# A change to a kernel

A Trainium2 kernel in raw Bass. Each change is traced through the code before it is run; then its result is given, and at the end why.

## The inputs

From the reference program:

~~~python
D_MODEL = 1024
BATCH = 1
SEQ = 1024
DEPTH = 2
DEC_BATCH = 8
DEC_SEQ = 1
PAST_LEN = 1024
PAGE_SIZE = 128
N_A = DEPTH // 2
N_B = DEPTH - N_A
M_HEADS = 4
M_DK = 128
M_DV = 256
M_CHUNK = 64
M_IN = 2 * M_HEADS * M_DK + 2 * M_HEADS * M_DV + 2 * M_HEADS
D_FF = 2816
CONV_W = 3
MLA_HEADS = 16
Q_LORA = 384
KV_LORA = 256
QK_NOPE = 64
QK_ROPE = 32
V_HEAD = 64
ROPE_THETA = 10000.0
Q_BLOCK = 128
ATT_SCALE = (QK_NOPE + QK_ROPE) ** -0.5
EPS = 1e-6
kernel_name = 'yoco_mlstm_mla_convffn_adaln_step'
~~~

The reference program's inputs, by name, type and shape:

~~~text
x_prompt: float32 [1, 1024, 1024]
x_sample: float32 [8, 1, 1024]
state_mlstm_C: float32 [1, 8, 4, 128, 256]
state_mlstm_n: float32 [1, 8, 4, 128]
state_mlstm_m: float32 [1, 8, 4]
state_conv: float32 [2, 8, 2, 2816]
cache_ckv: float32 [80, 128, 256]
cache_kpe: float32 [80, 128, 32]
page_table: int32 [8, 8]
c_prompt: float32 [1, 1024]
c_sample: float32 [8, 1024]
g_norm1: float32 [2, 1024]
g_norm2: float32 [2, 1024]
w_ada: float32 [2, 1024, 6144]
b_ada: float32 [2, 6144]
w_up: float32 [2, 1024, 5632]
w_conv: float32 [2, 3, 2816]
b_conv: float32 [2, 2816]
w_down: float32 [2, 2816, 1024]
w_m_in: float32 [1, 1024, 3080]
b_m_gates: float32 [1, 8]
g_m_head: float32 [1, 4, 256]
w_m_out: float32 [1, 1024, 1024]
g_kv_in: float32 [1024]
w_ada_kv: float32 [1024, 2048]
b_ada_kv: float32 [2048]
w_dkv: float32 [1024, 288]
g_kv: float32 [256]
w_uk: float32 [256, 16, 64]
w_uv: float32 [256, 16, 64]
w_dq: float32 [1, 1024, 384]
g_q: float32 [1, 384]
w_uq: float32 [1, 384, 1536]
w_o: float32 [1, 1024, 1024]
g_final: float32 [1024]
~~~

## The kernel

This version passes the check below. Parts that the changes do not touch are left out, as marked.

~~~python
from contextlib import ExitStack, contextmanager
import concourse.bass as bass
from concourse import mybir
F32 = mybir.dt.float32
F32R = mybir.dt.float32r
I32 = mybir.dt.int32
ALU = mybir.AluOpType
ACT = mybir.ActivationFunctionType
AX = mybir.AxisListType
P = 128
D = 1024
KT = D // P
SEQ = 1024
NS = 8
NT = SEQ + NS
CH = NT // 3
NC9 = NS + 1
HEADS = 4
DV = 256
NCK = SEQ // P
# ... lines 21 to 42 left out
T_HEAD, TPH = 3, 22
T_COLS = T_HEAD + 2
T_N1 = T_HEAD + HEADS * TPH
# ... lines 46 to 129 left out
def program(nc, t, ctx):
# ... lines 131 to 134 left out
    def slot(T):
        s = 3 * (T % 2)
        return ps[:, s:s + 3, 0:CH]
    def flat(T, n, off=0):
        o = 1536 * (T % 2) + off
        return psf[:, o:o + n]
# ... lines 141 to 166 left out
    ident = R("ident", [P, P])
    ones = R("ones", [P, P])
# ... lines 169 to 183 left out
    hs = R("h_tokens", [P, NCK, DV + 1])
# ... lines 185 to 197 left out
    sd, sh, sq2 = R("s_den", [P, 2, NS]), R("s_h", [P, 2, NS]), R("s_sq", [P, 2, NS])
# ... lines 199 to 214 left out
    M = dict(hnh=hnh_m, hnl=hnl_m, qT=nbuf_m[:, 0:NT], kT=nbuf_m[:, NT:2 * NT],
             vT=nbuf_m[:, 2 * NT:4 * NT].rearrange("p (j n) -> p j n", j=2),
             of=nbuf_m[:, 0:2 * NT].rearrange("p (j n) -> p j n", j=2),
             so=nbuf_m[:, 2 * NT:4 * NT].rearrange("p (j n) -> p j n", j=2),
             dm=dm, p=p_, wk=wk, qw=qw, oh=oh, ol=ol, hs=hs, va=va, bc=bc, cs=cs, caug=caug, ns=ns_,
             bs=bs, cols=cols, colh=colh, cmask=cmask, kiw=kiw, prod=prod, vs=vs, sd=sd, sh=sh,
             sq2=sq2, sv=sv, hv=hv, hd=hd, gh=gh, ghl=ghl, bg=bg, m0=m0, mp=mp, g=g_, li=li, lf=lf,
# ... lines 222 to 357 left out
    w_head = sem("w_head")
# ... lines 359 to 364 left out
    full = sem("full")
# ... lines 366 to 383 left out
    samp_dve = sem("samp_dve")
# ... lines 385 to 442 left out
    free = [sem("free0"), sem("free1")]
    kv_loaded = [[sem(f"kv_loaded{b}{s}") for s in range(GS)] for b in range(2)]
    A = Steps(nc.scalar, act_step)
    def fl(eng, T, i=0, tper=0):
        eng.wait_ge(full, T + 1 + i * tper)
    def ev(eng, T, i=0, tper=0):
        eng.wait_ge(free[T % 2], T // 2 + 1 + i * (tper // 2))
    def take(T, i=0, tper=0):
        if not (isinstance(i, int) and T // 2 + i * (tper // 2) == 0):
            nc.tensor.wait_ge(free[T % 2], T // 2 + i * (tper // 2))
# ... lines 453 to 458 left out
    def split_unit(u, i, per, free_fill, tper, n=KT):
        pool, s = nc.gpsimd, ring(u + per)
        pool.wait_ge(w_loaded[u % 2], (u // 2 + 1) * 16 + i * (per // 2 * 16))
        if free_fill is not None:
            fl(pool, free_fill, i, tper)
        for k in range(0, n, 2):
            ins = pool.tensor_tensor(hi[s][:, k:k + 2, :], raw[u % 2][:, k:k + 2, :],
                                     ones[:, :].unsqueeze(1).to_broadcast([P, 2, P]), ALU.mult)
# ... lines 467 to 489 left out
    def pe_ada_unit(a, bank, w):
        for k in range(2):
            kt = 2 * a + k
            q = 32 * (kt % 4)
            mm = nc.tensor.matmul(ps[q:q + 32, bank, :], sc[:, kt * NC9:kt * NC9 + 32],
                                  w[:, 4 * k:4 * k + 4, :].rearrange("p q c -> p (q c)"),
                                  start=(kt < 4), stop=(kt >= 4))
# ... lines 497 to 529 left out
    def pe_up(u, i, per, T, tper, xh, xl, wait_k=None, part_used=None, between=None):
        pe, s = nc.tensor, ring(u + per)
        pe.wait_ge(w_split, u + 1 + i * per)
        take(T, i, tper)
        for kt in range(KT):
            if wait_k is not None:
                pe.wait_ge(hn_ready, wait_k + kt)
            mm = products(lambda c: slot(T)[:, c, :], hi[s][:, kt, :], lo[s][:, kt, :],
                          xh[:, kt, :], xl[:, kt, :], THIRDS, kt == 0, kt == KT - 1)
            if part_used is not None and kt < KT - 1:
                mm.then_inc(part_used, 1)
            if between is not None and kt < KT - 1:
                between(kt)
        mm.then_inc(full, 1)
    def pe_up_two(u, T, xh, xl, wait_k, samples=0):
        pe, s = nc.tensor, (ring(u), ring(u + 1))
        pe.wait_ge(w_split, u + 2)
        for g in range(2):
            take(T + g)
        for kt in range(KT):
            pe.wait_ge(hn_ready, wait_k + max(kt, samples))
            for g in range(2):
                mm = products(lambda c: slot(T + g)[:, c, :], hi[s[g]][:, kt, :], lo[s[g]][:, kt, :],
                              xh[:, kt, :], xl[:, kt, :], THIRDS, kt == 0, kt == KT - 1)
                if kt == KT - 1:
                    mm.then_inc(full, 1)
    def pe_down(us, i, per, T, tper, tiles, tile_ready=None):
        nc.tensor.wait_ge(w_split, us[-1] + 1 + i * per)
        for m in range(KT):
            take(T + m, i, tper)
            for j, (u, (xh, xl)) in enumerate(zip(us, tiles)):
                if m == 0 and tile_ready is not None:
                    tile_ready(j)
                mm = products(lambda c: slot(T + m)[:, c, :], hi[ring(u + per)][:, m, :],
                              lo[ring(u + per)][:, m, :], xh, xl, THIRDS, j == 0, j == len(us) - 1)
            mm.then_inc(full, 1)
    def dve_add_down(T, i, tper, gate, tmp):
        dve = nc.vector
        for m in range(KT):
            fl(dve, T + m, i, tper)
            g = mod[:, gate + m, 0:1]
            v = slot(T + m)
# ... lines 572 to 577 left out
            dve.tensor_tensor(tmp[:, m, :], v[:, 2, SEQ - 2 * CH:CH], mod[:, gate + m, 1:NC9],
                              ALU.mult).then_inc(free[(T + m) % 2], 1)
# ... lines 580 to 582 left out
    def act_squares(n, x_final, B):
        act = nc.scalar
        for k in range(KT):
            x_final(k)
            used = 6 * n + (0 if k < 2 else max(1, k - 2))
            if used:
                act.wait_ge(sq_used, used)
# ... lines 590 to 615 left out
    def pe_total_prompt(n, T, B):
        pe = nc.tensor
        pe.wait_ge(sq_used, 6 * n + 6)
        take(T)
        for a, b in SUMS[:2]:
            pe.matmul(flat(T, b - a, a), ones[:, :], B["acc"][:, a:b], start=True, stop=False)
        pe.wait_ge(sq_ready, 9 * n + 8)
        for a, b in SUMS[:2]:
            pe.matmul(flat(T, b - a, a), ones[:, :], B["sq"][1][:, a:b], start=False, stop=True)
    def pe_total_samples(r, T, B):
        pe = nc.tensor
        pe.wait_ge(ss_ready, r + 1)
        pe.matmul(flat(T, NS, SEQ), ones[:, :], B["acc"][:, SEQ:NT], start=True, stop=True)\
          .then_inc(full, 1)
    def act_rstd(T, width, dst):
        act = nc.scalar
        A.link(act.activation(ln_now[:, :], ones[:, 0:1], ACT.Ln))
        fl(act, T)
        A.link(act.activation(dst, flat(T, NT), ACT.Ln, scale=1.0 / width, bias=eps[:, 0:1]))
        act.activation(dst, dst, ACT.Exp, scale=-0.5).then_inc(free[T % 2], 1)
    def dve_norm_out(n, T, gain, scale_tile, shift_tile, B, S, used=None, keep=False, between=None):
# ... lines 637 to 643 left out
        for k in range(KT + 1):
# ... lines 645 to 649 left out
            if k == (1 if used is None else 4):
# ... lines 651 to 655 left out
                if used is not None:
                    fl(dve, used)
# ... lines 658 to 666 left out
    def act_norm_out(n, shift_tile, B, used=None):
        act = nc.scalar
        for k in range(KT):
            if used is not None and k < KT - 1:
                act.wait_ge(hn_used, k + 1)
            elif used is not None:
                fl(act, used)
            act.wait_ge(xr_ready, 8 * n + k + 1)
            if k >= 2:
                act.wait_ge(hn_ready, 9 * n + k - (used is not None and k <= 4))
# ... lines 677 to 684 left out
    def sp_ffn(U, ada, l, F):
# ... lines 686 to 693 left out
        fl(nc.sync, (T_N1, T_N3)[l])
# ... lines 695 to 717 left out
    def pe_ffn(n, U, T, F, ada):
# ... lines 719 to 733 left out
        def down(i, per, tper, U2, T2):
            pe.wait_ge(h_ready, base + 2 * i)
            pe_down([U2, U2 + 1], i, per, T2, tper, [(hh[:, f, :], hl[:, f, :]) for f in range(2)])
# ... lines 737 to 749 left out
    def conv_tile(S_dve, F, f, i, T, tper, hbase):
# ... lines 751 to 769 left out
        fl(dve, T + 1, i, tper)
        dve.wait_ge(sil_ready, hbase + 2 * i + f + 1)
        dve.tensor_tensor(ht[:, f, :].rearrange("p (c n) -> p c n", n=CH),
                          si[:, :].rearrange("p (c n) -> p c n", n=CH), slot(T + 1),
                          ALU.mult).then_inc(free[(T + 1) % 2], 1)
# ... lines 775 to 778 left out
    def dve_ffn(S, n, layer, T, F, gate, ada):
# ... lines 780 to 783 left out
        def round_(i, tper, T2, first):
            S.done(dve.tensor_copy(F["cwl"][:, :, :], F["cw"][:, bass.ds(2 * i, 2), :]))
            S.link(dve.tensor_copy(F["cbl"][:, :, :, :], F["cb"][:, bass.ds(2 * i, 2), :, :]))
            conv_tile(S, F, 0, i, T2, tper, hbase)
            if ada is not None and first:
                dve_ada_rows(ada, 6)
            if not first:
                dve_add_down(T2 + 2, i, tper, gate, F["tmp"])
# ... lines 792 to 794 left out
            conv_tile(S, F, 1, i, T2 + (2 if first else 10), tper, hbase)
# ... lines 796 to 799 left out
            elif ada is not None:
# ... lines 801 to 810 left out
    def act_ffn(n, layer, T, F):
        act = nc.scalar
        hbase = 22 * layer
        def tile(f, i, T2, tper, first):
            if not first:
                act.wait_ge(cv_ready, hbase + 2 * i + f - 1)
            elif layer:
# ... lines 818 to 820 left out
            fl(act, T2, i, tper)
            act.activation(F["aext"][:, f, 2:].rearrange("p (c n) -> p c n", n=CH), slot(T2), ACT.Copy)\
               .then_inc(free[T2 % 2], 1)
            act.wait_ge(cv_ready, hbase + 2 * i + f + 1)
            act.activation(F["sil"][:, :], F["cv"][:, :], ACT.Silu).then_inc(sil_ready, 1)
            ev(act, T2 + 1, i, tper)
            if not first:
                fl(act, T + 13 - 12, i, 12)
            act.activation(F["hh"][:, f, :], F["htmp"][:, f, :], ACT.Copy).then_inc(hh_ready, 1)
        for f in range(2):
            tile(f, 0, T + 2 * f, 0, True)
        with act.Fori(1, 11) as i:
            for f in range(2):
                tile(f, i, T + 4 + 10 * f - 12, 12, False)
    def head_fill(h):
        if isinstance(h, int) and h == 0:
            return lambda k: T_HEAD + k - (k < 3)
        return lambda k: T_HEAD + k
    def sp_mlstm(M):
        sp = nc.sync
        rows, bc, bs = M["rows"], M["bc"], M["bs"]
        for k in range(4):
            load_unit(U_HEAD + k)
            if k:
                for a in range(2):
                    load_ada(4 * G_HEAD + 2 * (k - 1) + a)
        sp.wait_ge(rows_ready, 1)
        sp.dma_start(t["row_scratch"], rows[:, :, :]).then_inc(scratch, 16)
        sp.dma_start(t["m_prompt"], M["m"][:, SEQ - 1:SEQ]).then_inc(out_done, 16)
        sp.dma_start(t["m_sample"], M["m"][:, SEQ:NT]).then_inc(out_done, 16)
        sp.wait_ge(scratch, 16)
        sp.wait_ge(out_done, 32)
        def head_loads(h):
            rs = t["row_scratch"][bass.ds(h, 1)]
            sp.dma_start(bc[:, :, :], rs[:, 0:2, :].to_broadcast([P, 2, NT])).then_inc(head_loaded, 16)
            sp.dma_start(bs[:, :], rs[:, 2, SEQ:NT].to_broadcast([P, NS])).then_inc(head_loaded, 16)
            sp.dma_start(M["cs"][:, :, :], t["state_C"][bass.ds(h, 1)].rearrange("h b d v -> d (h b) v"))\
              .then_inc(head_loaded, 16)
            sp.dma_start(M["ns"][:, :], t["state_n"][bass.ds(h, 1)].rearrange("h d b -> d (h b)"))\
              .then_inc(head_loaded, 16)
        def head_outs(h):
            sp.dma_start(t["C_prompt"][bass.ds(h, 1)].rearrange("h d v -> d (h v)"), M["caug"][:, 0:DV])\
              .then_inc(head_out, 16)
            sp.dma_start(t["n_prompt"][bass.ds(h, 1)].rearrange("h d v -> d (h v)"), M["caug"][:, DV:DV + 1])\
              .then_inc(head_out, 16)
            sp.dma_start(t["C_sample"][bass.ds(h, 1)].rearrange("h b d v -> d (h b) v"), M["cs"][:, :, :])\
              .then_inc(head_out, 16)
            sp.dma_start(t["n_sample"][bass.ds(h, 1)].rearrange("h d b -> d (h b)"), M["ns"][:, :])\
              .then_inc(head_out, 16)
        def units(h, ks):
            for k in ks:
                load_unit(U_HEAD + k, h, UPH)
        def ada(h, ks):
            for k in ks:
                load_ada(4 * G_HEAD + k, h, 4 * GPH)
        def rest_of_head(h, ks):
            for k in ks:
                units(h, [k])
                ada(h, range(2 * k - 2, 2 * k))
        head_loads(0)
        rest_of_head(0, range(4, 7))
        units(0, [7])
        with sp.Fori(1, HEADS) as h:
            units(h, range(2))
            ada(h, range(2))
            sp.wait_ge(head_free, h)
            head_outs(h - 1)
            sp.wait_ge(head_out, 64 * h)
            head_loads(h)
            rest_of_head(h, range(2, 7))
            units(h, [7])
        sp.wait_ge(head_free, HEADS)
        head_outs(HEADS - 1)
        sp.wait_ge(head_out, 64 * HEADS)
    def pool_mlstm():
        used = [T_HEAD + f for f in (10 - TPH, -1, 0, 1, 3, 2, 8, 9)]
        used0 = [None, T_GATES, head_fill(0)(0), head_fill(0)(1), head_fill(0)(3), head_fill(0)(2)] + used[6:]
        def units(h, ks, shift=0):
            for k in ks:
                at = used0 if isinstance(h, int) and h + shift == 0 else used
                split_unit(U_HEAD + shift * UPH + k, h, UPH, at[k] + shift * TPH, TPH)
        split_unit(0, 0, 0, None, 0)
        split_unit(U_HEAD, 0, 0, None, 0)
        split_unit(U_HEAD + 1, 0, 0, T_GATES, 0)
        units(0, range(2, UPH))
        units(0, range(2), 1)
        with nc.gpsimd.Fori(1, HEADS - 1) as h:
            units(h, range(2, UPH))
            units(h, range(2), 1)
        units(HEADS - 1, range(2, UPH))
    def gate_rows(S, M):
        dve = nc.vector
        g, li, lf, m, b, rows, t3 = M["g"], M["li"], M["lf"], M["m"], M["b"], M["rows"], M["t3"]
        S.done(dve.memset(t3[:, :], 0.0))
        fl(dve, T_GATES)
        v = slot(T_GATES)
        c3 = lambda a: a.rearrange("p (c n) -> p c n", n=CH)
        S.done(dve.tensor_scalar(c3(li[:, :]), v[0:HEADS], M["bg"][:, 0:1], None, ALU.add))
        dve.tensor_copy(c3(g[:, :]), v[64:64 + HEADS]).then_inc(free[T_GATES % 2], 1)
        ev(dve, T_GATES)
        S.link(dve.tensor_scalar(g[:, :], g[:, :], M["bg"][:, 1:2], None, ALU.add))
        S.link(dve.tensor_scalar(lf[:, :], g[:, :], 0.0, None, ALU.min))
        S.done(dve.scalar_tensor_tensor(m[:, :], g[:, :], -1.0, g[:, :], ALU.mult, ALU.max))
        S.sync()
        dve.sem_inc(row_dve, 1)
        dve.wait_ge(row_act, 1)
        S.link(dve.tensor_tensor(lf[:, :], lf[:, :], g[:, :], ALU.subtract))
        S.done(dve.tensor_tensor_scan(m[:, 0:SEQ], lf[:, 0:SEQ], li[:, 0:SEQ], 0.0, ALU.add, ALU.max))
        S.done(dve.tensor_tensor_scan(b[:, 0:SEQ], M["reset"][:, :], lf[:, 0:SEQ], 0.0, ALU.mult, ALU.add))
        S.link(dve.tensor_tensor(b[:, SEQ:NT], lf[:, SEQ:NT], M["m0"][:, :], ALU.add))
        S.link(dve.tensor_tensor(m[:, SEQ:NT], b[:, SEQ:NT], li[:, SEQ:NT], ALU.max))
        S.link(dve.tensor_tensor(rows[:, 0, :], b[:, :], m[:, :], ALU.subtract))
        S.done(dve.tensor_tensor(t3[0:HEADS, :], li[:, 0:SEQ], b[:, 0:SEQ], ALU.subtract))
        S.done(dve.memset(M["mp"][:, 0:1], 0.0))
        ck = lambda a: a.rearrange("p (c n) -> p c n", n=P)
        S.done(dve.tensor_copy(M["mp"][:, 1:NCK], ck(m[:, 0:SEQ])[:, 0:NCK - 1, P - 1]))
        S.link(dve.tensor_copy(rows[:, 1, SEQ:NT], rows[:, 0, SEQ:NT]))
        S.done(dve.tensor_tensor(ck(rows[:, 1, 0:SEQ]), ck(rows[:, 0, 0:SEQ]),
                                 M["mp"][:, :].unsqueeze(2).to_broadcast([HEADS, NCK, P]), ALU.add))
        S.done(dve.tensor_tensor(rows[:, 0, SEQ:NT], li[:, SEQ:NT], m[:, SEQ:NT], ALU.subtract))
        S.done(dve.tensor_tensor(ck(g[:, 0:SEQ]), ck(t3[0:HEADS, :]),
                                 ck(rows[:, 0, 0:SEQ])[:, :, P - 1:P].to_broadcast([HEADS, NCK, P]),
                                 ALU.add))
        S.sync()
        dve.sem_inc(row_dve, 1)
        fl(dve, T_COLS)
        dve.tensor_copy(M["cols"][:, :, :, :].rearrange("p h q c -> p c q h"),
                        flat(T_COLS, SEQ).rearrange("p (c q z) -> p c q z", c=NCK, z=32)[:, :, 0:3, 0:HEADS])\
           .then_inc(free[T_COLS % 2], 1)
    def act_rows(M, second):
        act = nc.scalar
        g, m, rows, t3 = M["g"], M["m"], M["rows"], M["t3"]
        if not second:
            act.wait_ge(row_dve, 1)
            A.link(act.activation(g[:, :], m[:, :], ACT.Exp, scale=-1.0))
            act.activation(g[:, :], g[:, :], ACT.Ln, bias=1.0).then_inc(row_act, 1)
            return
        act.wait_ge(row_dve, 2)
        A.done(act.activation(rows[:, 1, :], rows[:, 1, :], ACT.Exp))
        A.done(act.activation(rows[:, 0, SEQ:NT], rows[:, 0, SEQ:NT], ACT.Exp))
# ... lines 961 to 965 left out
    def pe_mlstm(M):
# ... lines 967 to 969 left out
        qT, kT, vT, va, p_, wk, qw, ca, hs = (M[n] for n in ("qT", "kT", "vT", "va", "p", "wk", "qw", "caug", "hs"))
        ck = lambda a, c: a[:, c * P:(c + 1) * P]
        def cols():
            pe.wait_ge(rows_ready, 1)
            take(T_COLS)
            for c in range(NCK):
                mm = pe.transpose(flat(T_COLS, 96, c * P), M["t3"][:, c * P:(c + 1) * P], ident[0:96, 0:96])
            mm.then_inc(full, 1)
        def head(h):
            T = head_fill(h)
            for k in range(4):
                if k or not isinstance(h, int):
                    pe_up(U_HEAD + k, h, UPH, T(k), TPH, hnh, hnl)
                if isinstance(h, int) and k == 2:
                    cols()
                if k == 3:
                    pe_ada_turn(G_HEAD, 6, h, GPH)
                pe_ada_units(G_HEAD + k // 2, range(2 * (k % 2), 2 * (k % 2) + 2), 6 + k // 2, h, GPH,
                             G_HEAD if k == 0 else None)
            for k, src in ((4, kT[:, :]), (5, vT[:, 0, :]), (6, vT[:, 1, :])):
                ev(pe, T(k - 3), h, TPH)
                take(T(k), h, TPH)
                for c in range(NCK):
                    mm = pe.transpose(flat(T(k), P, c * P), ck(src, c), ident[:, :])
                if k == 6:
                    for j in range(2):
                        mm = pe.transpose(flat(T(6), P, 1024 + j * P)[0:NS], vT[:, j, SEQ:NT], ident[:, :])
                mm.then_inc(full, 1)
            ev(pe, T(0), h, TPH)
            take(T(7), h, TPH)
            for c in range(NCK):
                mm = pe.matmul(flat(T(7), P, c * P), ck(kT, c), ck(qT, c), start=True, stop=True)
            mm.then_inc(full, 1)
            pe_ada_turn(G_HEAD + 1, 7, h, GPH)
            def chunk(c):
                if c == 0:
                    for k in (4, 5, 6, 7):
                        ev(pe, T(k), h, TPH)
                    pe.wait_ge(qw_ready, 1 + h)
                    take(T(9), h, TPH)
                if c >= 2:
                    pe.wait_ge(h_free, c - 1 + 8 * h)
                H = flat(T(9), DV + 1, 512 * (c % 2))
                pe.matmul(H, ck(p_, c), va[:, c, :], start=True, stop=False)
                pe.wait_ge(c_upd, 1 + c + 8 * h)
                pe.matmul(flat(T(9), DV + 1, 1024), wk[:, c, :], va[:, c, :], start=True, stop=True)\
                  .then_inc(c_full, 1)
                mm = pe.matmul(H, ck(qw, c), ca[:, :], start=False, stop=True)
                mm.then_inc(full if c == NCK - 1 else h_full, 1)
            def sample_rows(g):
                pe.wait_ge(samp_dve, 1 + g + 5 * h)
                for b in range(4):
                    bb = 4 * g + b
                    mm = pe.matmul(flat(T(11), DV, b * DV), ident[0:NS, bb:bb + 1].to_broadcast([NS, P]),
                                   M["vs"][:, :], start=True, stop=True)
                mm.then_inc(samp_pe, 1)
            def sample_products():
                pe.wait_ge(samp_dve, 4 + 5 * h)
                pe.matmul(flat(T(11), NS, 1024), ones[:, :], M["prod"][:, :], start=True, stop=True)
                for j in range(2):
                    for b in range(NS):
                        o = 1024 + NS + j * NS + b
# ... lines 1032 to 1037 stand in the diff
            def beside_o1(kt):
                if kt in (0, 2):
                    if kt == 0:
                        take(T(11), h, TPH)
# ... lines 1042 to 1063 stand in the diff
                    lambda j: pe.wait_ge(hho_ready, 1 + j + 2 * h))
            pe_ada_turn(G_HEAD + 2, 6, h, GPH)
        head(0)
        with pe.Fori(1, HEADS) as h:
            head(h)
    def act_mlstm(M):
        act = nc.scalar
        act_rows(M, False)
        def head(h):
            T = head_fill(h)
            c3 = lambda a: a.rearrange("p (c n) -> p c n", n=CH)
            def evac(k, dst, func=ACT.Copy, **kw):
                fl(act, T(k), h, TPH)
                act.activation(c3(dst), slot(T(k)), func, **kw).then_inc(free[T(k) % 2], 1)
            evac(0, M["qT"][:, :], scale=float(P) ** -0.5)
            if isinstance(h, int):
                act_rows(M, True)
            evac(1, M["kT"][:, :])
            evac(2, M["vT"][:, 0, :])
            evac(3, M["vT"][:, 1, :])
            act.wait_ge(dm_ready, 1 + h)
            act.activation(M["dm"][:, :, :], M["dm"][:, :, :], ACT.Exp).then_inc(decay_ready, 1)
            fl(act, T(4), h, TPH)
            for c in range(NCK):
                ins = act.activation(M["wk"][:, c, :], flat(T(4), P, c * P), ACT.Copy,
                                     scale=M["colh"][:, 1, c:c + 1])
                if c < NCK - 1:
                    A.done(ins)
                else:
                    ins.then_inc(free[T(4) % 2], 1)
            act.wait_ge(head_loaded, 64 + 64 * h)
            for b in range(NS):
                ins = act.activation(M["cs"][:, b, :], M["cs"][:, b, :], ACT.Copy,
                                     scale=M["bc"][:, 1, SEQ + b:SEQ + b + 1])
                if b < NS - 1:
                    A.done(ins)
                else:
                    ins.then_inc(cs_scaled, 1)
            for c in range(NCK):
                if c == NCK - 2:
                    evac(8, M["so"][:, 0, :], ACT.Sigmoid)
                if c < NCK - 1:
                    act.wait_ge(h_full, c + 1 + 7 * h)
                else:
                    fl(act, T(9), h, TPH)
                A.link(act.activation(M["hs"][:, c, 0:DV], flat(T(9), DV, 512 * (c % 2)), ACT.Square,
                                      accum_out=M["hv"][:, 0, c:c + 1]))
                act.activation(M["hs"][:, c, :], flat(T(9), DV + 1, 512 * (c % 2)), ACT.Copy)\
                   .then_inc(h_free, 1)
            act.activation(M["hv"][:, 1, :], M["hv"][:, 0, :], ACT.Sqrt, scale=1.0 / DV)\
               .then_inc(hsq_ready, 1)
# ... lines 1115 to 1123 stand in the diff
        head(0)
        with A.loop(1, HEADS, M["act_per"]) as h:
            head(h)
    def dve_mlstm(S, M):
        dve = nc.vector
        gate_rows(S, M)
        ev(dve, T_COLS)
        def head(h):
            T = head_fill(h)
            bc, colh, caug, cs, ns = M["bc"], M["colh"], M["caug"], M["cs"], M["ns"]
            dve.wait_ge(head_loaded, 64 + 64 * h)
            S.link(dve.tensor_copy(colh[:, :, :], M["cols"][:, bass.ds(h, 1), :, :]))
            S.done(dve.memset(M["va"][:, :, DV:DV + 1], 1.0))
            dve.memset(caug[:, :], 0.0).then_inc(c_upd, 1)
            for c in range(NCK):
                ins = dve.scalar_tensor_tensor(M["dm"][:, c, :], bc[:, 0, c * P:(c + 1) * P],
                                               colh[:, 0, c:c + 1], M["cmask"][:, :], ALU.add, ALU.min)
                if c < NCK - 1:
                    S.done(ins)
                else:
                    ins.then_inc(dm_ready, 1)
            ev(dve, T(0), h, TPH)
            dve.tensor_tensor(M["qw"][:, :], M["qT"][:, 0:SEQ], bc[:, 1, 0:SEQ], ALU.mult)\
               .then_inc(qw_ready, 1)
            ev(dve, T(1), h, TPH)
            q_s, k_s = M["qT"][:, SEQ:NT], M["kT"][:, SEQ:NT]
            S.done(dve.tensor_tensor(M["kiw"][:, :], k_s, bc[:, 0, SEQ:NT], ALU.mult))
            S.link(dve.tensor_tensor(ns[:, :], ns[:, :], bc[:, 1, SEQ:NT], ALU.mult))
            S.link(dve.tensor_tensor(ns[:, :], ns[:, :], M["kiw"][:, :], ALU.add))
            S.done(dve.tensor_tensor(M["prod"][:, :], ns[:, :], q_s, ALU.mult))
            dve_ada_rows(G_HEAD, 6, h, GPH)
            dve_ada(G_HEAD, 6, h, GPH)
            dve_ada_rows(G_HEAD + 1, 7, h, GPH)
            for j in range(2):
                fl(dve, T(5 + j), h, TPH)
                if j:
                    dve.tensor_copy(M["vs"][:, :], flat(T(6), DV, 1024)[0:NS]).then_inc(samp_dve, 1)
                dve.tensor_copy(M["va"][:, :, j * P:(j + 1) * P],
                                flat(T(5 + j), SEQ).rearrange("p (c n) -> p c n", n=P))\
                   .then_inc(free[T(5 + j) % 2], 1)
            fl(dve, T(7), h, TPH)
            dve.wait_ge(decay_ready, 1 + h)
            dve.tensor_tensor(M["p"][:, :], flat(T(7), SEQ), M["dm"][:, :, :].rearrange("p c n -> p (c n)"),
                              ALU.mult).then_inc(free[T(7) % 2], 1)
            dve_ada(G_HEAD + 1, 7, h, GPH)
            for c in range(NCK):
                dve.wait_ge(c_full, c + 1 + 8 * h)
                dve.wait_ge(c_upd, c + 1 + 8 * h)
                if c < NCK - 1:
                    dve.wait_ge(h_full, c + 1 + 7 * h)
                else:
                    fl(dve, T(9), h, TPH)
                    dve.wait_ge(h_free, NCK + 8 * h)
                w = bc[:, 1, (c + 1) * P - 1:(c + 1) * P]
                dve.scalar_tensor_tensor(caug[:, :], caug[:, :], w, flat(T(9), DV + 1, 1024),
                                         ALU.mult, ALU.add)\
                   .then_inc(c_upd if c < NCK - 1 else free[T(9) % 2], 1)
            dve.wait_ge(cs_scaled, 1 + h)
            for g in range(2):
                dve.wait_ge(samp_pe, 1 + g + 3 * h)
                for b in range(4):
                    bb = 4 * g + b
                    ins = dve.scalar_tensor_tensor(cs[:, bb, :], flat(T(11), DV, b * DV),
                                                   M["kiw"][:, bb:bb + 1], cs[:, bb, :], ALU.mult, ALU.add)
                    if b < 3:
                        S.done(ins)
                    else:
                        ins.then_inc(samp_dve, 1)
            S.sync()
            dve.sem_inc(samp_dve, 1)
            hs, hd, hv = M["hs"], M["hd"], M["hv"]
            S.link(dve.scalar_tensor_tensor(hd[:, 0, :], hs[:, :, DV], -1.0, hs[:, :, DV], ALU.mult, ALU.max))
            S.link(dve.tensor_tensor(hd[:, 0, :], hd[:, 0, :], colh[:, 2, :], ALU.max))
            S.link(dve.reciprocal(hd[:, 1, :], hd[:, 0, :]))
            dve.wait_ge(hsq_ready, 1 + h)
            S.link(dve.tensor_tensor(hv[:, 1, :], hv[:, 1, :], hd[:, 1, :], ALU.mult))
            dve.tensor_tensor(hv[:, 1, :], hv[:, 1, :], hv[:, 1, :], ALU.mult).then_inc(hvar_ready, 1)
            dve.wait_ge(hdev_ready, 1 + h)
            S.link(dve.reciprocal(hd[:, 0, :], hv[:, 2, :]))
            S.link(dve.tensor_tensor(hd[:, 0, :], hd[:, 0, :], hd[:, 1, :], ALU.mult))
            dve.tensor_tensor(hs[:, :, 0:DV], hs[:, :, 0:DV],
                              hd[:, 0, :].unsqueeze(2).to_broadcast([P, NCK, DV]), ALU.mult)\
               .then_inc(hs_ready, 1)
            dve.wait_ge(samp_pe, 3 + 3 * h)
            sd, sh = M["sd"], M["sh"]
            S.link(dve.tensor_copy(sd[:, 1, :], flat(T(11), NS, 1024)))
            S.link(dve.scalar_tensor_tensor(sd[:, 0, :], sd[:, 1, :], -1.0, sd[:, 1, :], ALU.mult, ALU.max))
            S.link(dve.tensor_tensor(sd[:, 0, :], sd[:, 0, :], M["bs"][:, :], ALU.max))
            S.link(dve.reciprocal(sd[:, 1, :], sd[:, 0, :]))
            S.link(dve.tensor_tensor(sh[:, :, :], flat(T(11), 2 * NS, 1024 + NS)
# ... lines 1214 to 1220 stand in the diff
            dve.reciprocal(sd[:, 1, :], M["sv"][:, 1, :]).then_inc(free[T(11) % 2], 1)
            ev(dve, T(11), h, TPH)
# ... lines 1223 to 1239 stand in the diff
            dve_ada_rows(G_HEAD + 2, 6, h, GPH)
            dve.sem_inc(head_free, 1)
            dve.wait_ge(a_free, G_HEAD + 2 + h * GPH)
            dve_add_down(T(14), h, TPH, GT1, M["tmp"])
            dve_ada(G_HEAD + 2, 6, h, GPH)
        head(0)
        with S.loop(1, HEADS, M["dve_per"]) as h:
            head(h)
    HALVES = [(0, 512), (512, 1024)]
    ROWS = [slice(0, 104), slice(0, P)]
    MAX_ROWS = [slice(0, 96), slice(0, P)]
    AUG = [slice(96, 104), slice(32, 40)]
    ROT = [slice(64, 96), slice(0, 32)]
    HALF = [slice(0, 64), slice(64, P)]
    def ring_slot(step, n=SEQ, off=0):
        o = 1024 * (AT[step] % 3) + off
        return psf[:, o:o + n]
    def ring_take(step):
        F = AT[step]
        if F >= 3:
            nc.tensor.wait_ge(ring_free[F % 3], F // 3)
    def filled(eng, step):
        eng.wait_ge(ring_full, AT[step] + 1)
    def emptied(eng, step):
        eng.wait_ge(ring_free[AT[step] % 3], AT[step] // 3 + 1)
    def later(h, j):
        return 7 * h + j - 1
    def probabilities(N, h, j):
        return N["p0"][h % 2][:, :] if j == 0 else N["pr"][later(h, j) % 2][:, 0:SEQ - j * P]
    def unit_slot(name):
        return name[2] + 1 if name[0] == "out" else 0
    def unit_rows(name, tile):
        return tile[:, 0:2, :] if name[0] == "values" else tile[:, :, :]
    def split_rows(name, tile):
        return tile[:, name[2]:4:2, :] if name[0] == "values" else tile[:, :, :]
    def pool_split(name, after):
        pool, u, s = nc.gpsimd, U_PAIR + UNIT_AT[name], unit_slot(name)
        h_, l_, r_ = split_rows(name, hi[s]), split_rows(name, lo[s]), unit_rows(name, raw[u % 2])
        n = 2 if name[0] == "values" else KT
        pool.wait_ge(w_loaded[u % 2], (u // 2 + 1) * 16)
        if after is not None:
            filled(pool, after)
        pool.tensor_tensor(h_, r_, ones[:, :].unsqueeze(1).to_broadcast([P, n, P]), ALU.mult).then_inc(w_head, 1)
        pool.wait_ge(w_head, u + 1)
        pool.tensor_tensor(l_, r_, h_.bitcast(F32), ALU.subtract).then_inc(w_split, 1)
    def split_done(eng, name):
        eng.wait_ge(w_split, U_PAIR + UNIT_AT[name] + 1)
    def pool_attention(L, N):
        pool = nc.gpsimd
        fl(pool, T_DQ + 2)
        pool_split(("heads", 0), None)
        pool.wait_ge(lat_split, 2)
        pool.wait_ge(out_done, 16 * 6)
        cos = L["cos"]
        split_done(pool, ("heads", 0))
        def one(tile, r):
            n = r.stop - r.start
            v = ones[r, :].unsqueeze(1).to_broadcast([n, NCK, P])
            pool.tensor_tensor(tile[r, :].rearrange("p (t q) -> p t q", q=P), v, v, ALU.mult).then_inc(rows_set, 1)
        def zero(tile, r):
            pool.tensor_tensor(tile[r, :], cos[r, 0:SEQ], cos[r, 0:SEQ], ALU.subtract).then_inc(rows_set, 1)
# ... lines 1301 to 1353 left out
    def ident_row(r):
        return ones[r, :].unsqueeze(1).to_broadcast([r.stop - r.start, NCK, P])
# ... lines 1356 to 1363 left out
    def sp_mla():
# ... lines 1365 to 1367 left out
        for pos, name in enumerate(SPLIT_UNITS):
# ... lines 1369 to 1371 left out
            elif name[0] == "values":
# ... lines 1373 to 1378 left out
    def pe_latent(B, L):
# ... lines 1380 to 1384 left out
        for r, T, sums in ((3, T_CKN, L["ck_sum"]), (4, T_QN, L["cq_sum"])):
            pe.wait_ge(ss_ready, r + 1)
            take(T)
            for a, b in SUMS:
                mm = pe.matmul(flat(T, b - a, a), ones[:, :], sums[:, a:b], start=True, stop=True)
            mm.then_inc(full, 1)
# ... lines 1391 to 1412 left out
    def act_latent_raw(T, raw_, tiles):
        act = nc.scalar
        for k in range(tiles):
            fl(act, T + k)
            act.activation(raw_[:, k, :].rearrange("p (c n) -> p c n", n=CH), slot(T + k), ACT.Copy)\
               .then_inc(free[(T + k) % 2], 1)
# ... lines 1419 to 1424 left out
    def dve_latent(S, B, L):
        dve = nc.vector
        T = T_DKV + 2
        cos, sin, ta, tb = L["cos"], L["sin"], L["ta0"], L["tb0"]
        c3 = lambda a: a.rearrange("p (c n) -> p c n", n=CH)
        def rope_products():
            S.done(dve.tensor_tensor(c3(ta[64:96, :]), slot(T)[64:96], c3(cos[64:96, :]), ALU.mult))
            dve.tensor_tensor(c3(tb[64:96, :]), slot(T)[96:128], c3(sin[96:128, :]), ALU.mult)\
               .then_inc(free[T % 2], 1)
# ... lines 1434 to 1447 left out
    def pe_attention(L, N):
# ... lines 1449 to 1454 left out
        def sums(h):
# ... lines 1456 to 1459 left out
            for half in range(2):
                mm = pe.matmul(ring_slot(step, 512)[HALF[half]], ones[:, 0:64], tiles[:, :, half, :],
                               start=True, stop=True)
            mm.then_inc(ring_full, 1)
        def projection(step, part, p):
# ... lines 1465 to 1468 left out
            for kt in range(n):
                if step[0] == "rope" and kt == 1 and p:
                    sums(2 * p - 1)
                mm = products(lambda c: ring_slot(step, 512, 512 * c), hi[0][:, 3 * part + kt, :],
                              lo[0][:, 3 * part + kt, :], xh[:, kt, :], xl[:, kt, :], HALVES, kt == 0, kt == n - 1)
            mm.then_inc(ring_full, 1)
        def samples(p):
            if p:
                pe.wait_ge(o_free, 2 * p - 1)
            for part in range(2):
                for kt in range(3):
                    mm = products(lambda c: ps[:, 6, NS * part:NS * part + NS], hi[0][:, 3 * part + kt, :],
                                  lo[0][:, 3 * part + kt, :], cqh[:, kt, :], cql[:, kt, :], [(SEQ, NT)],
                                  kt == 0, kt == 2)
            mm.then_inc(smp_full, 1)
        def values(i, f):
# ... lines 1485 to 1487 left out
            for j in range(2 * f, 2 * f + 2):
                tk = slice(j * P, (j + 1) * P)
                for kt in range(2):
                    for p_, (a, b) in enumerate(((ckh, hi), (ckh, lo), (ckl, hi))):
                        mm = pe.matmul(ring_slot(step, 2 * P, (j % 2) * 2 * P), a[:, kt, tk],
                                       b[0][:, 2 * kt:2 * kt + 2, :].rearrange("p k c -> p (k c)"),
                                       start=(kt + p_ == 0), stop=(kt == 1 and p_ == 2))
# ... lines 1495 to 1515 left out
        def turn(h):
# ... lines 1517 to 1519 left out
            pe.transpose(ring_slot(step, P)[0:NCK], N["nm"][:, h % 2, :], ident[:, :]).then_inc(ring_full, 1)
# ... lines 1521 to 1569 left out
        for p in range(PAIRS):
# ... lines 1571 to 1574 left out
            for step in merged_fills(p) + score_fills(p, 0) + score_fills(p, 1):
                if step[0] == "max":
                    maxima(*step[1:])
                elif step[0] == "values":
                    values(*step[1:])
                elif step[0] == "out":
                    out(*step[1:])
                elif step[0] == "turn":
                    turn(*step[1:])
                elif step[0] == "scores":
                    scores(*step[1:])
                elif step[0] == "product":
# ... lines 1587 to 1595 left out
    def act_attention(L, N):
# ... lines 1597 to 1603 left out
        act.activation(N["id_r"][:, :], ident[:, :], ACT.Copy).then_inc(att_const, 1)
# ... lines 1605 to 1609 left out
        def exps(h):
            for j in range(NCK):
# ... lines 1612 to 1615 left out
                elif later(h, j) >= 2:
# ... lines 1617 to 1647 left out
    def dve_attention(S, L, N):
# ... lines 1649 to 1719 left out
        def evict(step):
# ... lines 1721 to 1726 left out
            elif step[0] == "turn":
                e = step[1] % 2
                filled(dve, step)
                dve.tensor_tensor(qh[e][AUG[e], :].rearrange("p (t q) -> p t q", q=P),
                                  ring_slot(step, P)[0:NCK].unsqueeze(1).to_broadcast([NCK, NCK, P]),
                                  ident[0:NCK, 0:NCK].unsqueeze(2).to_broadcast([NCK, NCK, P]),
                                  ALU.mult).then_inc(ring_free[F % 3], 1)
            elif step[0] == "out":
# ... lines 1735 to 1738 left out
            elif step[0] == "sums":
                row_inverse(step[1])
                normalize(step[1])
            elif step[0] == "convert":
# ... lines 1743 to 1764 left out
    def sp_samples(Z):
# ... lines 1766 to 1788 left out
        fl(sp, TS["q_latent",])
        for m in range(KT // 2):
            sp.dma_start(wo_half[:, :, m * P:(m + 1) * P], t["ada_units"][NMOD + m]).then_inc(wo_loaded, 16)
        fl(sp, TS["rotated", 0])
# ... lines 1793 to 1799 left out
    def pe_samples(Z, L, N):
        pe = nc.tensor
        for j in range(2):
            mm = pe.transpose(ps[0:NS, 7, j * P:(j + 1) * P], L["cks"][:, j, :], ident[:, :])
# ... lines 1804 to 1806 left out
        T = TS["q_latent",]
        take(T)
# ... lines 1809 to 1812 left out
        mm.then_inc(full, 1)
        ev(pe, T)
        T = TS["q_turned",]
        take(T)
        for r in range(4):
            for a in range(2):
                mm = pe.transpose(flat(T, P, (4 * a + r) * P), Z["qx"][:, (2 * r + a) * P:(2 * r + a + 1) * P],
                                  ident[:, :])
        mm.then_inc(full, 1)
        def keys(b, s, a):
# ... lines 1823 to 1825 left out
            take(T)
            for g in range(NCK):
                mm = pe.transpose(flat(T, P, g * P), Z["kc"][b][s][g // 4][:, g % 4, a * P:(a + 1) * P], ident[:, :])
            mm.then_inc(full, 1)
        def rotated(b):
            T = TS["rotated", b]
            take(T)
            for g in range(NCK):
                mm = pe.transpose(flat(T, P, g * P), Z["kp"][b][:, g, :, :].rearrange("p s r -> p (s r)"), ident[:, :])
            mm.then_inc(full, 1)
        def scores(b):
# ... lines 1837 to 1841 left out
            take(T)
# ... lines 1843 to 1852 left out
            mm.then_inc(full, 1)
        def probs(b):
            T = TS["probs", b]
            ev(pe, TS["scores", b])
            take(T)
            for g in range(NCK):
                pe.transpose(flat(T, P, g * P), Z["pr"][:, g * P:(g + 1) * P], ident[:, :])
            pe.matmul(flat(T, P, SEQ)[0:NS], Z["pr"][:, SEQ:SEQ + 1].to_broadcast([P, NS]), ident[:, :],
                      start=True, stop=True).then_inc(full, 1)
# ... lines 1862 to 1871 left out
        def o_turned(b):
            pe.wait_ge(z_ol, b + 1)
            for a in range(2):
                mm = pe.transpose(ps[:, 6 + b, Z_OT + a * P:Z_OT + (a + 1) * P], Z["ol"][:, a * P:(a + 1) * P],
                                  ident[:, :])
# ... lines 1877 to 1902 left out
        for half in range(2):
            for kt in range(KT):
                w = wo_half[:, kt, :] if half == 0 else wo_pairs[kt // 2][:, kt % 2, :]
                mm = pe.matmul(ps[QUARTER[kt % 4], 7 - half, :], Z["at"][:, kt * NS:kt * NS + 32], w,
                               start=(kt < 4), stop=(kt >= 4))
# ... lines 1908 to 1913 left out
    def turned_copy(eng, name, Z):
        T = TS[name]
        fl(eng, T)
        dst = Z["kT"][:, 0:SEQ] if name[0] == "rotated" else Z["cT"][name[2]][:, name[3], 0:SEQ]
        ins = eng.tensor_copy(dst, flat(T, SEQ)) if eng is nc.vector else eng.activation(dst, flat(T, SEQ), ACT.Copy)
        ins.then_inc(free[T % 2], 1)
    def act_samples(Z):
        act = nc.scalar
        def exps(b):
            T = TS["scores", b]
            act.wait_ge(z_nm, b + 1)
            act.activation(Z["pr"][:, :], flat(T, SEQ + 1), ACT.Exp, bias=Z["nm"][:, b:b + 1],
                           accum_out=Z["rs"][:, b:b + 1]).then_inc(free[T % 2], 1)
        act.wait_ge(sq_used, 6 * 3 + 6)
        for b in range(2):
            if b:
                fl(act, TS["scores", 0])
# ... lines 1931 to 1940 left out
    def dve_samples(S, Z, L, N):
# ... lines 1942 to 1950 left out
        T = TS["q_latent",]
        fl(dve, T)
        dve.tensor_copy(Z["qx"][:, :], flat(T, SEQ)).then_inc(free[T % 2], 1)
        T = TS["q_turned",]
        fl(dve, T)
        v = flat(T, SEQ).rearrange("p (a h w) -> p a h w", a=2, h=MH)[:, :, :, 0:NS]
        S.done(dve.tensor_copy(Z["ql"][:, 0, 0:NS, :].rearrange("p b h -> p h b"), v[:, 0]))
        dve.tensor_copy(Z["ql"][:, 1, 0:NS, :].rearrange("p b h -> p h b"), v[:, 1]).then_inc(free[T % 2], 1)
# ... lines 1959 to 1966 left out
        def maximum(b):
            T = TS["scores", b]
            fl(dve, T)
            dve.tensor_reduce(Z["nm"][:, b:b + 1], flat(T, SEQ + 1), AX.X, ALU.max, negate=True).then_inc(z_nm, 1)
        def turned_probs(b):
            T = TS["probs", b]
            fl(dve, T)
            if b:
                dve.wait_ge(z_pv, 1)
            S.done(dve.tensor_tensor(Z["prn"][:, :].rearrange("p (s h) -> p s h", s=GS),
                                     flat(T, P, SEQ)[0:NS].rearrange("p (s h) -> p s h", s=GS),
                                     ident[0:NS, GS * b:GS * b + GS].unsqueeze(2).to_broadcast([NS, GS, 32]),
                                     ALU.mult))
            S.link(dve.reciprocal(Z["ri"][:, b:b + 1], Z["rs"][:, b:b + 1]))
            dve.tensor_copy(Z["prT"][:, :, :].rearrange("p g h -> p (g h)"), flat(T, SEQ)).then_inc(free[T % 2], 1)
# ... lines 1982 to 2030 left out
    def _(sp):
        for dst, name in ((sc[:, 0:KT * NC9].rearrange("p (k c) -> p k c", c=NC9), "c"), (b_ada, "b_ada"), (gn, "gains"), (ident, "ident"), (cmask, "cmask"),
# ... lines 2033 to 2132 left out
    def _(dve):
        S = Steps(dve, dve_step)
        dve.memset(eps[:, :], EPS).then_inc(ones_ready, 1)
        dve.memset(ones[:, :], 1.0).then_inc(ones_ready, 1)
        dve.memset(sc[:, KT * NC9:], 0.0).then_inc(ones_ready, 1)
        dve.wait_ge(s_const, 10 * 16)
        S.link(dve.tensor_tensor(sel[:, :], ident[:, 0:NC9], ident[:, 32:32 + NC9], ALU.add))
        S.link(dve.tensor_tensor(sel[:, :], sel[:, :], ident[:, 64:64 + NC9], ALU.add))
        S.link(dve.tensor_tensor(sel[:, :], sel[:, :], ident[:, 96:96 + NC9], ALU.add))
# ... lines 2142 to 2173 left out
def kernel(**a):
# ... lines 2175 to 2212 left out
    for i in range(4):
        for pp in range(2):
            hs = slice(4 * i + 2 * pp, 4 * i + 2 * pp + 2)
            n = wuq[:, :, hs, 0:64].reshape(3, 128, 128)
            r = wuq[:, :, hs, 64:96].reshape(3, 128, 64)
            s = _np.concatenate([wuq[:, :, hs, 80:96], wuq[:, :, hs, 64:80]], axis=3).reshape(3, 128, 64)
            r = _np.concatenate([r, s], axis=2)
            uk = wuk[:, :, hs].reshape(2, 128, 128)
            units.append(tr(_np.concatenate([n, r, uk], axis=0), (1, 0, 2))[None])
            uv = _np.zeros((1, 128, 8, 128), f32)
            uv[0, :, 0:2] = tr(wuv[:, :, hs].reshape(2, 128, 128), (1, 0, 2))
# ... lines 2224 to 2236 left out
    reset = _np.ones((4, 1024), f32)
# ... lines 2238 to 2244 left out
    arrays = {
# ... lines 2246 to 2257 left out
        "ident": _np.eye(128, dtype=f32), "reset": reset,
# ... lines 2259 to 2285 left out
~~~

## The check

Each version is built for the chip and then run in the instruction-level simulator with its race detector on. The run must end, and the outputs must be finite and agree with the reference within bounds. A version can fail by a data race, a semaphore race, a deadlock, NaN or inf, wrong values, a read of memory that it has not written, or a refusal by the build. The simulator fills memory that was never written with NaN and refuses most reads of bytes that still belong to an earlier tile.

## Change 1, to the kernel above

~~~diff
--- before.py
+++ after.py
@@ -1032,6 +1032,12 @@
                         mm = pe.matmul(flat(T(11), 1, o), M["cs"][:, b, j * P:(j + 1) * P],
                                        qT[:, SEQ + b:SEQ + b + 1], start=True, stop=True)
                 mm.then_inc(samp_pe, 1)
+            def sample_squares():
+                pe.wait_ge(samp_dve, 5 + 5 * h)
+                for j in range(2):
+                    mm = pe.matmul(flat(T(11), NS, 1024 + 64), ones[:, :], M["sq2"][:, j, :],
+                                   start=(j == 0), stop=(j == 1))
+                mm.then_inc(full, 1)
             def beside_o0(kt):
                 if kt:
                     chunk(kt - 1)
@@ -1042,22 +1048,19 @@
                     sample_rows(kt // 2)
                 elif kt == 4:
                     sample_products()
+                elif kt == 6:
+                    sample_squares()
             pe_up(U_HEAD + 4, h, UPH, T(8), TPH, hnh, hnl, between=beside_o0)
             pe_ada_units(G_HEAD + 2, range(2), 6, h, GPH, G_HEAD + 1)
             chunk(NCK - 2)
             chunk(NCK - 1)
             pe_up(U_HEAD + 5, h, UPH, T(10), TPH, hnh, hnl, between=beside_o1)
             pe_ada_units(G_HEAD + 2, range(2, 4), 6, h, GPH)
-            pe.wait_ge(samp_dve, 5 + 5 * h)
-            for j in range(2):
-                mm = pe.matmul(flat(T(11), NS, 1024 + 64), ones[:, :], M["sq2"][:, j, :],
-                               start=(j == 0), stop=(j == 1))
-            mm.then_inc(full, 1)
             pe.wait_ge(hs_ready, 1 + h)
             for j in range(2):
-                take(T(12 + j), h, TPH)
+                take(T(13 - j), h, TPH)
                 for c in range(NCK):
-                    mm = pe.transpose(flat(T(12 + j), P, c * P), hs[:, c, j * P:(j + 1) * P], ident[:, :])
+                    mm = pe.transpose(flat(T(13 - j), P, c * P), hs[:, c, j * P:(j + 1) * P], ident[:, :])
                 mm.then_inc(full, 1)
             pe_down([U_HEAD + 6, U_HEAD + 7], h, UPH, T(14), TPH,
                     [(M["oh"][:, j, :], M["ol"][:, j, :]) for j in range(2)],
@@ -1115,9 +1118,10 @@
             act.wait_ge(hvar_ready, 1 + h)
             act.activation(M["hv"][:, 2, :], M["hv"][:, 1, :], ACT.Sqrt, bias=eps[:, 0:1])\
                .then_inc(hdev_ready, 1)
-            evac(10, M["so"][:, 1, :], ACT.Sigmoid)
             act.wait_ge(samp_var, 1 + h)
             act.activation(M["sv"][:, 1, :], M["sv"][:, 0, :], ACT.Sqrt).then_inc(samp_dev, 1)
+            fl(act, T(11), h, TPH)
+            act.activation(c3(M["so"][:, 1, :]), slot(T(10)), ACT.Sigmoid).then_inc(free[T(10) % 2], 1)
             for j in range(2):
                 act.wait_ge(of_ready, j + 1 + 2 * h)
                 act.activation(M["oh"][:, j, :], M["of"][:, j, :], ACT.Copy).then_inc(oh_ready, 1)
@@ -1214,7 +1218,7 @@
                                      .rearrange("p (j b) -> p j b", b=NS),
                                      sd[:, 1:2, :].to_broadcast([P, 2, NS]), ALU.mult))
             dve.tensor_tensor(M["sq2"][:, :, :], sh[:, :, :], sh[:, :, :], ALU.mult).then_inc(samp_dve, 1)
-            fl(dve, T(11), h, TPH)
+            fl(dve, T(10), h, TPH)
             dve.tensor_scalar(M["sv"][:, 0, :], flat(T(11), NS, 1024 + 64), 1.0 / DV, EPS, ALU.mult, ALU.add)\
                .then_inc(samp_var, 1)
             dve.wait_ge(samp_dev, 1 + h)
@@ -1223,17 +1227,18 @@
             S.link(dve.tensor_tensor(sh[:, :, :], sh[:, :, :], sd[:, 1:2, :].to_broadcast([P, 2, NS]), ALU.mult))
             S.link(dve.tensor_copy(M["ghl"][:, :], M["gh"][:, bass.ds(h, 1), :]))
             for j in range(2):
-                of, T2 = M["of"], T(12 + j)
+                of, T2 = M["of"], T(13 - j)
                 ev(dve, T(8 + 2 * j), h, TPH)
                 S.done(dve.scalar_tensor_tensor(of[:, j, SEQ:NT], sh[:, j, :], M["ghl"][:, j:j + 1],
                                                 M["so"][:, j, SEQ:NT], ALU.mult, ALU.mult))
-                fl(dve, T2, h, TPH)
+                fl(dve, T(12 + j), h, TPH)
                 dve.scalar_tensor_tensor(of[:, j, 0:SEQ], flat(T2, SEQ), M["ghl"][:, j:j + 1],
                                          M["so"][:, j, 0:SEQ], ALU.mult, ALU.mult)\
                    .then_inc(free[T2 % 2], 1)
                 ev(dve, T2, h, TPH)
                 S.sync()
                 dve.sem_inc(of_ready, 1)
+            for j in range(2):
                 dve.wait_ge(oh_ready, j + 1 + 2 * h)
                 dve.tensor_tensor(M["ol"][:, j, :], M["of"][:, j, :], M["oh"][:, j, :].bitcast(F32),
                                   ALU.subtract).then_inc(hho_ready, 1)
~~~

### Trace

1. The diff, hunk by hunk.
 - PE gains `sample_squares()`: waits `samp_dve`, two matmuls into `flat(T(11), NS, 1088)`, increments `full`.
 - `beside_o1` calls it at `kt == 6`; the old block after the second `pe_ada_units` goes, with its wait and its `full` increment. The hs transposes fill `T(13 - j)` in place of `T(12 + j)`.
 - ACT: `evac(10, ...)` becomes `fl(act, T(11))` plus a Sigmoid from `slot(T(10))`, placed after `samp_dev`.
 - DVE: the wait before `sv` becomes `fl(dve, T(10))`.
 - DVE: `T2` becomes `T(13 - j)`, the wait is `fl(T(12 + j))`, and the `oh_ready`/`ol` part moves to a second loop.

2. Fill numbers, head 0: `head_fill(0)(k)` gives `3 + k` for k >= 3, so T(8)=11, T(9)=12, T(10)=13, T(11)=14, T(12)=15, T(13)=16, T(14)=17. `slot` goes by parity: T(8), T(10), T(12), T(14) in slot 1 (banks 3-5); T(9), T(11), T(13) in slot 0 (banks 0-2). `fl(eng, T)` waits `full >= T + 1`, a count of increments and not the name of a fill.

3. New order of `full` increments on PE. Before, `pe_up(U_HEAD + 5 ...)` took `full` to 14 and the squares took it to 15. Now `between(kt)` runs after the products of each kt < 7, so at kt = 6 the squares raise `full` to 14. The kt = 7 products come next, and `mm.then_inc(full, 1)` of `pe_up` raises it to 15. The total for the head is unchanged, and the fills from T(14) on keep their counts. Every waiter on the values 14 and 15 must therefore be reread.

4. DVE waiter: `fl(dve, T(10))` is `full >= 14`, which is the squares. It then reads `flat(T(11), NS, 1088)`, the squares' output. That matches.

5. ACT waiter: `fl(act, T(11))` is `full >= 15`, the end of `pe_up` into `slot(T(10))`. It then frees `free[1]`. That matches.

6. Can PE stall at kt = 6 for ever? The fifth `samp_dve` comes from `sq2`. DVE gets there after `hsq_ready`, `hdev_ready`, and `samp_pe >= 3` from `sample_products()` at kt = 4. ACT gives `hdev_ready` after the chunks, and no longer waits for the T(10) fill before `samp_dev`. DVE's `samp_var` needs only the squares. No cycle; the removed PE wait is the same one, moved.

7. Squares and the PSUM slots. The squares write bank 2, columns 64-71 past 1024. DVE's reads of that bank (`sd`, `sh`) precede `sq2` through `S.link`, and `sq2` gives the awaited `samp_dve`. So no bank conflict with them. The kt = 7 products write banks 3-5 while DVE reads bank 2. The two groups are in different banks, so the squares' `start` clears nothing of the T(10) group: the Trainium skill's PSUM page says a first matmul clears the bits of its own bank only.

8. Swapped transposes. j = 0 takes T(13)=16: `free[0] >= 8`, the release of T(11) by `dve.reciprocal(sd...)`. j = 1 takes T(12)=15: `free[1] >= 7`, ACT's release of T(10). `full` goes to 16, then 17. DVE at j = 0 waits `fl(T(12))` = 16 and reads slot 0, right; at j = 1 it waits 17 and reads slot 1, right. Its `free` increments go to 0 then 1, and `pe_down` takes T(14)=17 with `free[1] >= 8`, the T(12) release. Closed.

9. Second DVE loop: ACT waits `of_ready` 1 and 2, each given before any `oh_ready` wait, and the `ol` operations then wait 1 and 2. `hho_ready` still comes twice per head. Closed by `dve.wait_ge(oh_ready, j + 1 + 2 * h)` before each `ol`.

10. Remaining waiters on 14: Pool. `used = [T_HEAD + f for f in (10 - TPH, -1, ...)]`, so `used[0] = 3 + 10 - 22 = -9`. `units(0, range(2), 1)` calls `split_unit(U_HEAD + 8, 0, 8, -9 + 22, 22)`, hence `fl(pool, 13, 0, 22)`: `full >= 14`. In the loop, h = 1 gives `full >= 36` and h = 2 gives 58, each T(10)+1 of that head. This wait was not altered.

11. What does that wait protect? `split_unit` then writes `hi[s][:, k:k + 2, :]`, with `s` a ring slot. Is that the slot which `pe_up(U_HEAD + 5 ...)` reads? The definition of `ring` is left out. The printed lines use `hi[0]`, and `unit_slot` gives `name[2] + 1`, seemingly slots 1 and 2: three show. Unit 6 is split after `full` for T(8), unit 7 after T(9), both before unit 5's use ends at T(10) and both live until `pe_down`. So units 5, 6 and 7 hold three different slots. The next head's unit 0 can use neither 6's nor 7's, since it waits only for T(10), before `pe_down`. With three slots that leaves unit 5's, and a wait on T(10), unit 5's own fill, fits exactly that.

12. With the change, `full = 14` is met by the squares. PE has yet to run kt = 7: `products(..., hi[s][:, kt, :], lo[s][:, kt, :], ...)` with kt = 7. Pool may start `pool.tensor_tensor(hi[s][:, k:k + 2, :], raw...)` and reaches k = 6, which covers columns 6 and 7. Does anything else order the two? Pool's other wait is `w_loaded` for the raw unit. SP loads the next head's unit 0 in `units(h, range(2))` ahead of `sp.wait_ge(head_free, h)`, so it does not depend on PE's kt = 7. Pool's preceding split, unit 7, waits for T(9) only. Some of `split_unit`'s remaining lines are left out, but the first-half write is printed without a further wait in front of it. PE and Pool have separate queues, and the Trainium skill's overview states that engines synchronize only through semaphores. So Pool's writes of `hi[s][:, 6:8, :]` and PE's read of `hi[s][:, 7, :]` are unordered.

13. Does timing save it? Pool goes pair by pair and would probably reach k = 6 after PE's kt = 7, so values may come out right; the order is still absent, and a race detector judges by that. Heads 0, 1 and 2 each have the case; the last head has no successor unit.

14. Weighing. The PSUM, `free`, ACT and DVE renumbering is consistent. Pool's `fl` on T(10) kept the old meaning of count 14, and now passes one matmul group early. The forecast is a data race in the split weight slot between Pool's next-head unit 0 and PE's last products of unit 5. The residual doubt is the unprinted `ring`.

Verdict before the run: it fails with a data race (chance of passing: 10 in 100).

### Result

The version failed with a data race.

~~~text
RaceCondition: Single-core race (core 0)
WRITE(w_hi1_53) without proper synchronization with prior op READ(w_hi1_53) which is PE instruction #675, but this WRITE is only synchronized with PE instructions through #669.
Prior Instruction I-5662 :  PE Matmult out=[dt.float32@ps_set+2560:[[4096, 128], [1, 344]]] in=[dt.float32r@hn_rest_m_72_set+7912:[[8256, 128], [1, 344]], dt.float32r@w_hi1_53_set+896:[[1024, 128], [1, 128]]] start_tensor_calc=False stop_tensor_calc=False tile_size=(128, 128) tile_position=(0, 0) 
Current Instruction I-2210 :  PL TensorTensor out=[dt.float32r@w_hi1_53_set+768:[[1024, 128], [1, 256]]] in=[dt.float32@w_raw1_51_set+768:[[1024, 128], [1, 256]], dt.float32@ones_66_set:[[128, 128], [0, 2], [1, 128]]] op=AluOpType.mult  update:S[w_head]++1
Prior Instruction Traceback:
  File 
~~~

## Trying a fix

Steps 10 to 12 found it: PE reads `w_hi1_53` at +896 (kt = 7) while Pool writes 256 elements from +768 (kt 6 and 7). `used[0]` must now name T(11), whose count 15 ends unit 5; other printed waits on 14 and 15 are already matched.

~~~diff
--- before.py
+++ after.py
@@ -894,5 +894,5 @@
         sp.wait_ge(head_out, 64 * HEADS)
     def pool_mlstm():
-        used = [T_HEAD + f for f in (10 - TPH, -1, 0, 1, 3, 2, 8, 9)]
+        used = [T_HEAD + f for f in (11 - TPH, -1, 0, 1, 3, 2, 8, 9)]
         used0 = [None, T_GATES, head_fill(0)(0), head_fill(0)(1), head_fill(0)(3), head_fill(0)(2)] + used[6:]
         def units(h, ks, shift=0):
~~~

Pool's wait becomes `full >= 15` for the unit after head 0, then 37 and 59, each raised by the last product of `pe_up(U_HEAD + 5, ...)`. Pool has split units 5 to 7 before it, so PE needs nothing from behind the wait and no cycle forms. `used0` is untouched. The remaining risk is an unprinted waiter on count 14, or a second race among the swapped transposes that the first one hid; both look small. Chance of passing: 88 in 100.

The patched version passed the check.

The pass confirms that Pool's wait on count 15, and 37 and 59 for the later heads, orders the split after unit 5's products, and that no second fault shows in the check; the patched version was not run on a chip. The patch cures the fault and gives back the order that the kernel before the change had: the split waits for the end of unit 5's products, which the change itself, not the patch, has placed after the squares. It keeps every hunk of the change, and the printed lines show no other place to mend.

## Why change 1 failed

`full` is a plain count and `fl` waits for a number, so a wait names whichever event raises the count to that number. Before the change, T(10)+1 was the end of `pe_up(U_HEAD + 5 ...)`, and that protected the weights. The repair's `11 - TPH` names the same event under its new count. The skill's overview calls unsynced access a real hazard; a chip could read the next head's weights, though its timing is not run.

The trace in hindsight. The forecast of a data race was right, and steps 10 to 12 decided it. Step 11 inferred the slot because `ring` is left out; the message settles that both accesses are to one slot. Step 12 rested partly on unprinted lines of `split_unit`; the message shows that they supply no order, and the patched version's pass shows that the count was all that was missing. Step 13's guess that values may come out right was not run.

To carry over. When a counted increment is moved ahead of another on the same semaphore, list every waiter on both values, including those on other engines whose numbers sit in a table such as `used`, and check which event each value now marks.
